# Ordering and placement of the DVE mask pass over the transposed attention probabilities, relative to the ScalarE copy of the same PSUM bank

A Trainium2 kernel in raw Bass, reviewed for correctness before it was run.

## The reference

~~~python
import math
import jax, jax.numpy as jnp
from jax import lax
import numpy as np
D_MODEL = 1024
BATCH = 1
SEQ = 1024
DEPTH = 1
N_Q_HEADS = 8
N_KV_HEADS = 2
HEAD_DIM = 64
GQA_GROUP = N_Q_HEADS // N_KV_HEADS
ATTN_WIDTH = N_Q_HEADS * HEAD_DIM
KV_WIDTH = N_KV_HEADS * HEAD_DIM
WINDOW = 128
BLOCK = 128
N_BUCKETS = 32
MAX_DISTANCE = 128
POOL_WINDOWS = (2, 4, 8, 16)
N_POOL_GROUPS = len(POOL_WINDOWS)
POOL_WIDTH = D_MODEL // 2
POOL_GROUP_DIM = POOL_WIDTH // N_POOL_GROUPS
MIX_WIDTH = ATTN_WIDTH + POOL_WIDTH
IN_WIDTH = ATTN_WIDTH + 2 * KV_WIDTH + POOL_WIDTH
D_FF = 2816
MACARON_WEIGHT = 0.5
PLE_DIM = 256
EPS = 1e-6
NEG_INF = -1e30
kernel_name = "hybrid_swa_sink_pool_macaron_ple"
def rms_norm(x, gain):
    xf = x.astype(jnp.float32)
    y = xf * lax.rsqrt(jnp.mean(xf * xf, axis=-1, keepdims=True) + EPS)
    return (y * gain.astype(jnp.float32)).astype(x.dtype)
def swiglu(h, w_gu, w_down):
    g, u = jnp.split(h @ w_gu, 2, axis=-1)
    return (jax.nn.silu(g) * u) @ w_down
def t5_bucket(dist):
    n = jnp.maximum(dist, 0)
    max_exact = N_BUCKETS // 2
    nf = jnp.maximum(n, 1).astype(jnp.float32)
    large = max_exact + (jnp.log(nf / max_exact) / math.log(MAX_DISTANCE / max_exact)
                         * (N_BUCKETS - max_exact)).astype(jnp.int32)
    large = jnp.minimum(large, N_BUCKETS - 1)
    return jnp.where(n < max_exact, n, large)
def sliding_window_attention(q, k, v, rel_bias, sinks):
    B, S = q.shape[0], q.shape[1]
    nb = S // BLOCK
    q = q.reshape(B, nb, BLOCK, N_KV_HEADS, GQA_GROUP, HEAD_DIM)
    k = k.reshape(B, nb, BLOCK, N_KV_HEADS, HEAD_DIM)
    v = v.reshape(B, nb, BLOCK, N_KV_HEADS, HEAD_DIM)
    pad = ((0, 0), (1, 0), (0, 0), (0, 0), (0, 0))
    k_ctx = jnp.concatenate([jnp.pad(k, pad)[:, :-1], k], axis=2)
    v_ctx = jnp.concatenate([jnp.pad(v, pad)[:, :-1], v], axis=2)
    scores = jnp.einsum('bnqhgd,bnkhd->bnhgqk', q, k_ctx).astype(jnp.float32)
    scores = scores * (1.0 / math.sqrt(HEAD_DIM))
    qi = jnp.arange(BLOCK)[:, None]
    kj = jnp.arange(2 * BLOCK)[None, :]
    dist = qi + BLOCK - kj
    bias = rel_bias[t5_bucket(dist)]
    bias = jnp.transpose(bias, (2, 0, 1)).reshape(
        N_KV_HEADS, GQA_GROUP, BLOCK, 2 * BLOCK).astype(jnp.float32)
    key_pos = jnp.arange(nb)[:, None, None] * BLOCK - BLOCK + kj[None]
    valid = ((dist >= 0) & (dist < WINDOW))[None] & (key_pos >= 0)
    scores = jnp.where(valid[None, :, None, None], scores + bias, NEG_INF)
    sink = jnp.broadcast_to(
        sinks.astype(jnp.float32).reshape(N_KV_HEADS, GQA_GROUP)[None, None, :, :, None, None],
        scores.shape[:-1] + (1,))
    probs = jax.nn.softmax(jnp.concatenate([scores, sink], axis=-1), axis=-1)[..., :-1]
    out = jnp.einsum('bnhgqk,bnkhd->bnqhgd', probs.astype(v.dtype), v_ctx)
    return out.reshape(B, S, ATTN_WIDTH)
def multiscale_pool(u, pool_w, pool_scale):
    B, S, _ = u.shape
    uf = u.astype(jnp.float32)
    c = jnp.pad(jnp.cumsum(uf, axis=1), ((0, 0), (1, 0), (0, 0)))
    t = jnp.arange(S)
    means = []
    for g, w in enumerate(POOL_WINDOWS):
        cg = c[..., g * POOL_GROUP_DIM:(g + 1) * POOL_GROUP_DIM]
        lo = jnp.maximum(t + 1 - w, 0)
        s = cg[:, 1:] - jnp.take(cg, lo, axis=1)
        cnt = (t + 1 - lo).astype(jnp.float32)[None, :, None]
        means.append(s / cnt)
    mean = jnp.stack(means, axis=2)
    d = (mean - uf.reshape(B, S, N_POOL_GROUPS, POOL_GROUP_DIM)).astype(u.dtype)
    y = jnp.einsum('bsgc,gcd->bsgd', d, pool_w).reshape(B, S, POOL_WIDTH)
    return y * pool_scale
def setup_inputs(seed: int = 0) -> dict:
    key = jax.random.key(seed)
    ks = jax.random.split(key, 24)
    f32 = jnp.float32
    def nrm(k, shape, scale):
        return jax.random.normal(k, shape, f32) * scale
    def gain(k, shape):
        return 1.0 + 0.05 * jax.random.normal(k, shape, f32)
    L = DEPTH
    return {
        "x": nrm(ks[0], (BATCH, SEQ, D_MODEL), 1.0),
        "p": nrm(ks[1], (DEPTH, BATCH, SEQ, PLE_DIM), 1.0),
        "ffn1_norm": gain(ks[2], (L, D_MODEL)),
        "ffn1_w_gu": nrm(ks[3], (L, D_MODEL, 2 * D_FF), D_MODEL ** -0.5),
        "ffn1_w_down": nrm(ks[4], (L, D_FF, D_MODEL), D_FF ** -0.5),
        "mix_norm": gain(ks[5], (L, D_MODEL)),
        "w_in": nrm(ks[6], (L, D_MODEL, IN_WIDTH), D_MODEL ** -0.5),
        "q_norm": gain(ks[7], (L, HEAD_DIM)),
        "k_norm": gain(ks[8], (L, HEAD_DIM)),
        "rel_bias": nrm(ks[9], (N_BUCKETS, N_Q_HEADS), 0.5),
        "sinks": nrm(ks[10], (L, N_Q_HEADS), 1.0),
        "pool_w": nrm(ks[11], (L, N_POOL_GROUPS, POOL_GROUP_DIM, POOL_GROUP_DIM), POOL_GROUP_DIM ** -0.5),
        "pool_scale": gain(ks[12], (L, POOL_WIDTH)),
        "w_out": nrm(ks[13], (L, MIX_WIDTH, D_MODEL), MIX_WIDTH ** -0.5),
        "ffn2_norm": gain(ks[14], (L, D_MODEL)),
        "ffn2_w_gu": nrm(ks[15], (L, D_MODEL, 2 * D_FF), D_MODEL ** -0.5),
        "ffn2_w_down": nrm(ks[16], (L, D_FF, D_MODEL), D_FF ** -0.5),
        "ple_norm": gain(ks[17], (L, D_MODEL)),
        "ple_w_gate": nrm(ks[18], (L, D_MODEL, D_MODEL), D_MODEL ** -0.5),
        "ple_b_gate": nrm(ks[19], (L, D_MODEL), 0.02),
        "ple_w_proj": nrm(ks[20], (L, PLE_DIM, D_MODEL), PLE_DIM ** -0.5),
        "ple_post_norm": gain(ks[21], (L, D_MODEL)),
    }
def reference(x, p, ffn1_norm, ffn1_w_gu, ffn1_w_down, mix_norm, w_in, q_norm, k_norm,
              rel_bias, sinks, pool_w, pool_scale, w_out, ffn2_norm, ffn2_w_gu, ffn2_w_down,
              ple_norm, ple_w_gate, ple_b_gate, ple_w_proj, ple_post_norm):
    B, S, _ = x.shape
    for i in range(DEPTH):
        x = x + MACARON_WEIGHT * swiglu(rms_norm(x, ffn1_norm[i]), ffn1_w_gu[i], ffn1_w_down[i])
        h = rms_norm(x, mix_norm[i])
        proj = h @ w_in[i]
        q, k, v, u = jnp.split(
            proj, [ATTN_WIDTH, ATTN_WIDTH + KV_WIDTH, ATTN_WIDTH + 2 * KV_WIDTH], axis=-1)
        q = rms_norm(q.reshape(B, S, N_Q_HEADS, HEAD_DIM), q_norm[i])
        k = rms_norm(k.reshape(B, S, N_KV_HEADS, HEAD_DIM), k_norm[i])
        v = v.reshape(B, S, N_KV_HEADS, HEAD_DIM)
        a = sliding_window_attention(q, k, v, rel_bias, sinks[i])
        m = multiscale_pool(u, pool_w[i], pool_scale[i])
        x = x + jnp.concatenate([a, m], axis=-1) @ w_out[i]
        x = x + MACARON_WEIGHT * swiglu(rms_norm(x, ffn2_norm[i]), ffn2_w_gu[i], ffn2_w_down[i])
        gate = jax.nn.sigmoid(rms_norm(x, ple_norm[i]) @ ple_w_gate[i] + ple_b_gate[i])
        e = rms_norm(p[i] @ ple_w_proj[i], ple_post_norm[i])
        x = x + gate * e
    return x
_drawn_inputs = setup_inputs
def setup_inputs(seed=0):
    import zlib
    import numpy as np
    out = dict(_drawn_inputs(seed))
    spreads = {}
    factors = {'ffn1_norm': 2.8,
     'q_norm': 8.0,
     'k_norm': 8.0,
     'sinks': 178.351,
     'ffn2_norm': 3.611,
     'ple_norm': 25.298,
     'ple_b_gate': 62.304,
     'ple_post_norm': 9.432,
     'rel_bias': 3.211,
     'pool_scale': 4.248}
    for name, (base, spread) in spreads.items():
        noise = np.random.default_rng([zlib.crc32(name.encode()), seed]).standard_normal(out[name].shape)
        drawn = base * np.exp(spread * noise) if base else spread * noise
        out[name] = __import__('jax').numpy.asarray(drawn.astype(out[name].dtype))
    for name, factor in factors.items():
        out[name] = (out[name] * factor).astype(out[name].dtype)
    return out
~~~

## The kernel before

This version failed with a data race:

~~~text
PsumBankConflict: PSUM bank conflict (core 0): DVE READ(bank4) and the earlier Activation READ(bank4) both use PSUM bank 4, partitions 0-31, and nothing orders them: the earlier instruction is Activation instruction #506 and engine DVE is only synchronized with Activation instructions through #505. Two engines may not access one 2048-byte PSUM bank within the same 32-partition quadrant at the same time, reads included and whether or not their bytes overlap (here partitions 0-127 on Activation and 0-127 on DVE): the bank is one single-ported RAM per partition and the hardware does not arbitrate. On trn2 the NEFF runs to completion and NRT reports TRAINIUM_NC_ERROR_TYPE_PSUM_COLLISION (NRT_EXEC_COMPLETED_WITH_ERR, code 1004), a colliding read can return corrupted data and a colliding Activation or DVE write is mostly dropped; measured for every pairing of a PE write, an Activation read or write and a DVE read or write in one block, clean across quadrants and across banks. Order the two with a semaphore wait, or put them on different banks. (neuron-cc's scheduler fences such pairs, in a pass concourse does not run; Tile serializes the accesses to each PSUM bank.)
Prior Instruction I-12166 : ACT Activation wait:S[pv_made]>=2 out=[dt.float32@probsT_155_set:[[1024, 128], [1, 512]]] in=[dt.float32@bank4_set:[[512, 128], [1, 512]], 0, 1, 0] func=ActivationFunctionType.Copy  update:S[probsT_copied]++1
[cut]
~~~

Parts that the change does not touch are left out, as marked.

~~~python
import math
from contextlib import ExitStack
import numpy as np
import concourse.bass as bass
from concourse import mybir
F32 = mybir.dt.float32
F32R = mybir.dt.float32r
ACT = mybir.ActivationFunctionType
ALU = mybir.AluOpType
P = 128
D_MODEL = 1024
SEQ = 1024
N_Q_HEADS = 8
N_KV_HEADS = 2
HEAD_DIM = 64
ATTN_WIDTH = N_Q_HEADS * HEAD_DIM
N_BUCKETS = 32
MAX_DISTANCE = 128
POOL_WINDOWS = (2, 4, 8, 16)
WINDOW = 128
assert WINDOW == P
D_FF = 2816
PLE_DIM = 256
MACARON_WEIGHT = 0.5
EPS = 1e-6
NEG_INF = -1e30
KT = D_MODEL // P
KH = KT // 2
PT_TILES = PLE_DIM // P
HALF = SEQ // 2
NB = SEQ // P
HB = NB // 2
HPK = N_Q_HEADS // N_KV_HEADS
NG = len(POOL_WINDOWS)
HALO = max(POOL_WINDOWS)
FT = D_FF // P
FH = FT // 2
UNIT = KT * P
SKEW = 2 * P
C_G = {"ffn1": 0, "mix": 8, "ffn2": 16, "ple": 24, "post": 32}
C_BGATE, C_PSCALE, C_QN, C_KN, C_SINK, C_EPS, C_EPSQ = 40, 48, 52, 53, 54, 62, 63
C_FAR = 64
N_SMALL = 65
C_GAIN = [C_G["ffn1"], C_G["mix"], C_G["ffn2"], C_G["ple"]]
K_ID, K_ONES, K_BLK, K_RC = 0, P, 2 * P, 3 * P
N_CONST = K_RC + NG * HALO
K_AHEAD, K_BEHIND = N_CONST, N_CONST + P
N_CONST_IN = N_CONST + 2 * P
W_PROJ, W_IN, N_IN = 0, 2, 10
W_OUT = W_IN + N_IN
W_GATE = W_OUT + KT
N_MIXU = 2 * N_IN + 2 * KT
U_POOLW, U_MIX = 0, 1
U_GATE = U_MIX + N_MIXU
SLOTS = 4
LAG = 5
P1, P2, Q6, Q7, Q5, Q4, Q3 = range(7)
A21 = 7
PRODUCTS = 7
QUAD_F = [f + h * FH for f in range(FH) for h in (0, 1)]
QUADS = FT
ORDER1 = [P1, Q6, Q7, Q5, P2, Q4, Q3]
CONV = [(q, u, a) for a in (0, 1) for q in (0, 1) for u in (0, 1)]
CONV_AT = {x: n for n, x in enumerate(CONV)}
CONV_BANK = [0, 2, 6, 4, 1, 3, 5, 7]
FIRST = len(CONV)
NQ = QUADS - 2
GU_SEQ = [(q, s) for q in range(2, QUADS) for s in ORDER1]
GU_AT = {x: FIRST + n for n, x in enumerate(GU_SEQ)}
NGU = FIRST + len(GU_SEQ)
NG0 = 4 + NQ
TR = 10
ADDS = [Q5, Q6, Q7, Q4]
LOS1 = ORDER1
ORDER2 = [P1, P2, Q6, Q5, Q3, Q7, Q4]
STEPS = PRODUCTS * FH
RING = 6
STEP_INC = FH + 3
EARLY = 3
WD_AT = {P1: 0, P2: 2, Q3: 3}
LAST = [(0, 1), (1, 3), (3, 5), (5, 7)]
WDC_AT = {Q5: 0, Q7: 1, Q4: 2, Q6: 3}
N_WD = 2 * FH
RES_FFN = 2 * KT
RES_MIX = 2 * KT
MADE = [("h", 0, k) for k in range(KT)]
# ... lines 87 to 89 left out
MADE_AT = {x: i for i, x in enumerate(MADE)}
N_MADE = len(MADE)
SPLIT = [("h", a, k) for a in (0, 1) for k in range(KT)]
SPLIT += [("s", s, kk) for s in (Q6, Q7, Q5, Q3) for kk in range(KH)]
SPLIT_AT = {x: i for i, x in enumerate(SPLIT)}
N_S = len(SPLIT)
TOK1_ORDER = [4, 5, 6, 7, 0, 1, 2, 3]
T_ITEMS = list(range(FIRST))
T_EARLY = [1] * (KT - 1)
T_GAP = 1
NET = 8
WARM = 3
E_QUAD = 3
BAND_QUAD = 4
E_LOAD, E_SUM, E_STD, E_INV, E_STORE = 29, 46, 48, (50, 53), 60
COL_Q, COL_K, COL_V, COL_U = 0, 4, 5, 6
POOLS = [(a, g) for a in (0, 1) for g in range(NG)]
def mix_plan():
# ... lines 108 to 113 left out
    def split_pool(u):
        return [("psplit", *POOLS[u // 2])] if u % 2 else []
    order = [win(0, "q", t) for t in range(1, HPK)] + [win(0, "u", g) for g in range(NG)] + [win(1, "k")]
    tiles = [0, 1, 1, 1, 2, 2, 2, 0]
    for j, step in enumerate(order):
        plan.append(step)
        plan += [("qks", 0, "q", j), ("qkn", 0, "q", j)] if j < HPK else [("vt", 0)] if j == HPK else []
        plan += [("vd", 0)] if j == HPK + 1 else []
        plan += [("tile", 3, k) for k in range(sum(tiles[:j]), sum(tiles[:j + 1])) if k <= KT]
        if step == win(0, "u", 0):
# ... lines 124 to 126 left out
    ready = {2: [("vt", 1)], 3: [("vd", 1)], 4: [("qks", 1, "q", 0)], 5: [("qks", 1, "q", 1)], 6: [("qks", 1, "q", 2)],
             7: [("qks", 1, "q", 3)]}
    for u in range(NB):
        plan.append(("scores", u))
        plan += split_pool(u)
# ... lines 132 to 139 left out
        plan.append(("probs", u))
    plan += [win(1, "u", NG - 1), ("pv", NB - 1)]
    for u in range(NB, 2 * NB):
        g = u - NB
        plan += [("scores", u)] + split_pool(u) + [("wout", 0, g)]
        plan += pooling(u)
        if u > NB:
            plan.append(("pv", u - 1))
        plan.append(("probs", u))
    plan += [("wouts",), ("pv", 2 * NB - 1), ("norm", 4)]
    for d in range(KT):
        plan.append(("wout", 1, d))
# ... lines 152 to 155 left out
PLAN = mix_plan()
def dram_unit(what, i):
    return W_IN + {"q": COL_Q, "k": COL_K, "v": COL_V, "u": COL_U}[what] + i
MAIN = [("proj", a, d) for a in (0, 1) for d in range(KT)]
MAIN += [s for s in PLAN if s[0] in ("win", "pool", "wout")]
MAIN_AT = {s: n for n, s in enumerate(MAIN)}
MIXU = [s for s in PLAN if s[0] in ("win", "wout")]
MIXU_AT = {s: m for m, s in enumerate(MIXU)}
# ... lines 164 to 166 left out
POOLW_STEP = FH + 7
U_QUAD = (3, 4)
GQ = KT // 2
GATE_SEQ = [(P1, 0), (P1, 1), (P1, 2), (P2, 0), (P1, 3), (P2, 1), (P2, 2), (P2, 3)]
GATE_SEQ += [(s, j) for s in (Q4, Q6, Q7, Q5, Q3) for j in range(GQ)]
GATE_AT = {x: n for n, x in enumerate(GATE_SEQ)}
GATE_SUM = 2
GATE_UNITS = [("p", j) for j in range(GQ)] + [("a", j) for j in range(GQ)] + [("b", j) for j in range(GQ)]
GATE_UNITS += [("c", 0), ("c", 1)]
UNIT_PART = {P1: ("p", 0), P2: ("p", 1), Q6: ("a", 0), Q4: ("a", 1), Q7: ("b", 0), Q5: ("b", 1)}
# ... lines 177 to 181 left out
UNIT_READ = [max(n for n, x in enumerate(GATE_SEQ) if gate_part(*x)[0] == m) + 1 for m in range(len(GATE_UNITS))]
GATE_OUT = [(0, 2 * j) for j in range(GQ)] + [(1, 2 * j) for j in range(GQ)]
GATE_OUT += [(1, 2 * j + 1) for j in range(GQ)] + [(0, 2 * j + 1) for j in range(GQ)]
LAST_OUT = 4 * GQ - 1
E_FIRST = 28
E_SCALE = [30, 31, 32] + list(range(46, 55)) + list(range(59, 63))
assert len(E_SCALE) == 2 * KT
GATE_S = [(s, kk) for s in (Q6, Q5, Q7, Q3) for kk in range(KH)]
MIX_SEQ = [("w2", j) for j in range(GQ)] + [(x, j) for j in range(GQ) for x in ("w3", "c21")]
MIX_SEQ += [(x, j) for x in ("c22", "c12") for j in range(GQ)]
MIX_AT = {x: i for i, x in enumerate(MIX_SEQ)}
GATE_S_AT = {x: i for i, x in enumerate(GATE_S)}
TOK1_POS = {k: i for i, k in enumerate(TOK1_ORDER)}
U_GATE0 = N_IN + KT
N_SPLIT = U_GATE0 + len(GATE_UNITS)
SPLITS = [list(range(U_GATE0)), list(range(U_GATE0, N_SPLIT))]
UNIT_LOADS = [1 if u < U_GATE0 else {"p": 1, "a": 1, "b": 2, "c": 2}[GATE_UNITS[u - U_GATE0][0]] for u in range(N_SPLIT)]
UNIT_SUMS = [0 if u < U_GATE0 else {"p": 0, "a": 3, "b": 2, "c": 0}[GATE_UNITS[u - U_GATE0][0]] for u in range(N_SPLIT)]
# ... lines 200 to 216 left out
FREED = freed_table()
# ... lines 218 to 220 left out
QKS = [s for s in PLAN if s[0] == "qks"]
QKS_AT = {s[1:]: i for i, s in enumerate(QKS)}
N_PARTS = HPK + 2
H_AT = {2: 0, 3: 1, 6: 2, 7: 3}
def program(nc, xT, pT, units, gu, wd, poolw, small, const, onehot, rel, band_row, band, hl, e_dram, actc, wdc, x1, out):
    with ExitStack() as ctx:
# ... lines 227 to 233 left out
        KB = 1024
# ... lines 235 to 245 left out
        const_sb = keep("const_sb", (P, N_CONST))
        stats = keep("stats", (P, 6, HPK))
        rel_sb = keep("rel_sb", (N_BUCKETS, N_Q_HEADS))
        x_sb = place("x_sb", (P, KT, SEQ), r0)
# ... lines 250 to 307 left out
        UB = HALO + HALF
        q_sb = place("q_sb", (P, HPK, SEQ), r2)
        ub_at = r2 + 16 * KB
        ub = place("ub", (P, NG, UB), ub_at)
        win_a = place("win_a", (P, UB), ub_at + 4 * NG * UB)
        win_b = place("win_b", (P, UB), ub_at + 4 * (NG + 1) * UB)
        probs_at = ub_at + 4 * (NG + 2) * UB
        probs = place("probs", (P, HPK, P), probs_at)
        ahead = place("ahead", (P, P), probs_at + 2 * KB)
        probsT = place("probsT", (P, 2, HPK * P), probs_at + 4 * KB)
        qb_at = probs_at + 8 * KB
        assert qb_at + 2 * KB <= r2 + 40 * KB
# ... lines 320 to 322 left out
        bias = place("bias", (P, N_Q_HEADS, P), r2 + 44 * KB)
        v_apart = place("v_apart", (P, NB - 1, P), r2 + 48 * KB)
        behind = place("behind", (P, P), r2 + 48 * KB + 512 * (NB - 1))
        qs_hi = [place("qs_hi0", (P, HALF), cb + 38 * KB, F32R), place("qs_hi1", (P, HALF), cb + 32 * KB, F32R)]
        qs_lo = [place("qs_lo0", (P, HALF), qb_at, F32R), place("qs_lo1", (P, HALF), g0_at[0], F32R)]
        blk_r = place("blk_r", (P, P), extra_at + 2 * KB, F32R)
        k_sb = place("k_sb", (P, SEQ), r2 + 52 * KB)
        v_sb = place("v_sb", (P, NB, P), r2 + 56 * KB)
        d_hi = place("d_hi", (P, HALF), r2 + 60 * KB, F32R)
        d_lo = place("d_lo", (P, HALF), r2 + 62 * KB, F32R)
# ... lines 333 to 375 left out
        NEGM, ES, DEN, RCP = range(4)
# ... lines 377 to 385 left out
        RAW_OF = {P1: B11, P2: B21, Q3: B22}
        bank = [ctx.enter_context(nc.psum_tensor(f"bank{i}", [P, 512], F32)) for i in range(8)]
        main_bank = bank[0:2]
        proj_bank, band_bank = bank[0:4], bank[4]
        score_bank, probsT_bank, pv_bank, sum_bank = bank[2:4], bank[4:6], bank[6], bank[7]
        def bank_of(q, s):
            if s in (P1, P2):
# ... lines 393 to 408 left out
        def sem(name):
            return ctx.enter_context(nc.semaphore(name))
# ... lines 411 to 450 left out
        scores_made, scores_biased, exp_made = sem("scores_made"), sem("scores_biased"), sem("exp_made")
        probs_normed, probs_turned = sem("probs_normed"), sem("probs_turned")
        probsT_copied, probsT_masked = sem("probsT_copied"), sem("probsT_masked")
        scores_folded, v_parted = sem("scores_folded"), sem("v_parted")
        pv_made, attn_rounded, attn_split = sem("pv_made"), sem("attn_rounded"), sem("attn_split")
        dve_step, pool_step = sem("dve_step"), sem("pool_step")
        y_made, y_out = sem("y_made"), sem("y_out")
# ... lines 458 to 520 left out
        XS = 5 * KH
        J = {s: j for j, s in enumerate(ORDER2)}
# ... lines 523 to 530 left out
        def _(sp):
# ... lines 532 to 629 left out
            def ffn(ph, first_units):
# ... lines 631 to 633 left out
                for q in range(1, QUADS):
# ... lines 635 to 653 left out
                    if ph == 0 and q == BAND_QUAD:
                        sp.wait_ge(band_row_out, 16)
                        sp.dma_start(band, band_row.unsqueeze(1).to_broadcast([N_Q_HEADS, P, SKEW])).then_inc(band_out, 16)
                    if q == QUADS - 1:
                        ring_load(ph, 4)
# ... lines 659 to 662 left out
                for i in range(RING, STEPS):
# ... lines 664 to 684 left out
                    if i == 4 * FH:
                        if ph == 0:
# ... lines 687 to 690 left out
                            sp.dma_start(bias[:, :, :], skewed).then_inc(bias_in, 16)
                            sp.dma_start(behind[:, :], const[:, K_BEHIND:K_BEHIND + P]).then_inc(bias_in, 16)
                    if ph == 1 and i == E_FIRST - 1:
                        for j in range(NET):
# ... lines 695 to 729 left out
            for m in range(SLOTS, N_MIXU):
                unit_load(U_MIX + m)
                if MIXU[m] == ("wout", 1, 1):
                    sp.wait_ge(scores_made, 2 * NB)
                    quad_load(1, 0)
                    quad_load(1, 1)
# ... lines 736 to 764 left out
        def _(pool):
# ... lines 766 to 770 left out
            def pool_input(a, g):
# ... lines 772 to 781 left out
                if a == 0:
                    first, c = slice(HALO, 2 * HALO), K_RC + g * HALO
                    link(pool.tensor_tensor(s[:, first], s[:, first], const_sb[:, c:c + HALO], ALU.mult))
                    body = slice(2 * HALO, UB)
                link(pool.tensor_scalar(s[:, body], s[:, body], 1.0 / w, 1.0, ALU.mult, ALU.mult))
                link(pool.tensor_tensor(s[:, HALO:UB], s[:, HALO:UB], u[:, HALO:UB], ALU.subtract))
                if i:
                    pool.wait_ge(main_made, MAIN_AT[("pool", *POOLS[i - 1])] + 1)
                link(pool.tensor_scalar(d_hi[:, :], s[:, HALO:UB], 1.0, 1.0, ALU.mult, ALU.mult))
                link(pool.tensor_tensor(d_lo[:, :], s[:, HALO:UB], plain(d_hi[:, :]), ALU.subtract))
                pool.tensor_scalar(u[:, 0:HALO], u[:, HALF:UB], 1.0, 1.0, ALU.mult, ALU.mult).then_inc(pool_in, 1)
            def down_weights(ph):
                blocks = [wdr[:, b // 2, (b % 2) * 2 * P:(b % 2 + 1) * 2 * P] for b in range(4)]
# ... lines 795 to 825 left out
        def _(pe):
# ... lines 827 to 867 left out
            def wait_first_bank(ph, q, u, a):
# ... lines 869 to 876 left out
                elif b < 4:
                    pe.wait_ge(scores_biased, 2 * NB * HPK)
                elif b < 6:
                    pe.wait_ge(probsT_copied, 2 * NB)
                    pe.wait_ge(probsT_masked, 2 * NB - 2)
                elif b == 6:
                    pe.wait_ge(attn_split, 2 * NB)
                if b == 7:
                    pe.wait_ge(std_made, 4 * ph + 2)
# ... lines 886 to 1009 left out
            def pv(u):
                b = u // 2
                pe.wait_ge(probsT_copied, u + 1)
                pe.wait_ge(v_copied, b // HB + 1)
                if u:
                    pe.wait_ge(attn_split, u)
                if b:
                    pe.wait_ge(probsT_masked, u - 1)
                    pe.wait_ge(v_parted, 1 if b < HB else 2)
                for kv in range(N_KV_HEADS):
                    d = slice(kv * HEAD_DIM, (kv + 1) * HEAD_DIM)
                    last = pe.matmul(pv_bank[d, 0:2 * P], v_sb[:, b, d], probsT[:, 0, kv * 2 * P:(kv + 1) * 2 * P],
                                     start=True, stop=b == 0)
                if b:
                    for kv in range(N_KV_HEADS):
                        d = slice(kv * HEAD_DIM, (kv + 1) * HEAD_DIM)
                        last = pe.matmul(pv_bank[d, 0:2 * P], v_apart[:, b - 1, d],
                                         probsT[:, 1, kv * 2 * P:(kv + 1) * 2 * P], start=False, stop=True)
                last.then_inc(pv_made, 1)
            seen = set()
            for step in PLAN:
# ... lines 1031 to 1059 left out
                elif kind == "scores":
                    u = step[1]
                    b, off = u // 2, (P if u < 2 else 0)
                    if u == 0:
                        pe.wait_ge(res_added, RES_FFN)
                    pe.wait_ge(qk_normed, QKS_AT[(b // HB, "q", HPK - 1)] + 1)
                    if u:
                        pe.wait_ge(scores_biased, HPK * u)
                    for j in (0, 2, 1, 3):
                        kv, h = round_head(u, j)
# ... lines 1070 to 1074 left out
                elif kind == "probs":
                    u = step[1]
                    if u >= 2:
                        pe.wait_ge(probsT_copied, u - 1)
                    if u >= 4:
                        pe.wait_ge(probsT_masked, u - 3)
                    for h in range(HPK):
                        if h % 2 == 0:
                            pe.wait_ge(probs_normed, HPK * u + h + 2)
                        last = pe.transpose(probsT_bank[u % 2][:, h * P:(h + 1) * P], probs[:, h, :], ident)
                    last.then_inc(probs_turned, 1)
                elif kind == "pv":
                    if step[1] < 2 * NB - 1:
                        pv(step[1])
                elif kind == "pool":
# ... lines 1090 to 1096 left out
                elif kind == "wouts":
                    pe.wait_ge(pool_split, NG * 2)
                    for d in (0, 1):
# ... lines 1100 to 1102 left out
                        pe.wait_ge(*unit_ready(U_MIX + m))
                        terms(main_bank[n % 2], m % SLOTS, 1, range(HPK, KT), stop=False)
                        if d == 0:
                            pv(2 * NB - 1)
                    norm_sum(4)
                elif kind == "wout":
                    n, m, a = MAIN_AT[step], MIXU_AT[step], step[1]
                    pe.wait_ge(attn_split, NB * (a + 1))
                    if a and step[2] < 2:
                        terms(main_bank[n % 2], m % SLOTS, a, range(HPK), start=False).then_inc(main_made, 1)
                        continue
                    wait_main_bank(n)
# ... lines 1115 to 1160 left out
        def _(act):
# ... lines 1162 to 1366 left out
            for step in PLAN:
# ... lines 1368 to 1410 left out
                elif kind == "scores":
                    u = step[1]
                    for pair in (0, 1):
                        act.wait_ge(scores_biased, HPK * u + 2 * pair + 2)
                        for h in (2 * pair, 2 * pair + 1):
                            act.activation(probs[:, h, :], probs[:, h, :], ACT.Exp, bias=stats[:, NEGM, h:h + 1],
                                           scale=-1.0, accum_out=stats[:, DEN, h:h + 1])
                        for h in (2 * pair, 2 * pair + 1):
                            last = act.activation(stats[:, ES, h:h + 1], col(C_SINK + u % 2 * HPK + h), ACT.Exp,
                                                  bias=stats[:, NEGM, h:h + 1], scale=-1.0)
                        last.then_inc(exp_made, 1)
                elif kind == "probs":
                    u = step[1]
                    act.wait_ge(probs_turned, u + 1)
                    if u:
                        act.wait_ge(pv_made, u)
                    act.activation(probsT[:, 0, :], probsT_bank[u % 2][:, :], ACT.Copy).then_inc(probsT_copied, 1)
                elif kind == "pv":
                    u = step[1]
                    act.wait_ge(pv_made, u + 1)
                    half, at, ps = values_of(u)
                    act.activation(h_hi[half][at], ps, ACT.Copy).then_inc(attn_rounded, 1)
                elif kind == "pool":
                    n, a, g = MAIN_AT[step], *step[1:]
                    act.wait_ge(main_made, n + 1)
                    act.activation(h_hi[a][:, HPK + g, :], main_bank[n % 2][:, :], ACT.Copy,
                                   scale=col(C_PSCALE + g)).then_inc(pool_rounded, 1)
                elif kind == "wout":
# ... lines 1439 to 1488 left out
        def _(dve):
# ... lines 1490 to 1505 left out
            def norm_tile(nrm, k):
# ... lines 1507 to 1509 left out
                dve.scalar_tensor_tensor(hn_of(nrm, k), x_sb[:, k, tok(nrm % 2)], col(g), rstd[nrm % 2][:, :],
                                         ALU.mult, ALU.mult).then_inc(h_normed, 1)
            def split_tile(nrm, k):
                dve.wait_ge(h_rounded, h_count(nrm, k))
# ... lines 1514 to 1519 left out
            def make_h(ph, a, k):
                x = x_sb[:, k, tok(a)]
                if ph and k == 0:
                    dve.wait_ge(x1_out[a], 16 * KT)
                dve.scalar_tensor_tensor(x, x, col(C_GAIN[2 * ph] + k), rstd[a][:, :], ALU.mult, ALU.mult).then_inc(s_made, 1)
            def split_s(ph, *what):
                dve.wait_ge(s_rounded, s_count(ph, *what))
# ... lines 1527 to 1583 left out
            def gated(ph, q):
# ... lines 1585 to 1588 left out
                dve.wait_ge(g0_made, g0_count(ph, q))
                dve.tensor_tensor(acts[:, (P1, P2)[odd], :], g0[i][:, :], w2[i][:, :], ALU.mult).then_inc(act_made, 1)
                dve.wait_ge(g1_made, q_count(ph, q))
                dve.tensor_tensor(acts[:, (A21, Q4)[odd], :], w3[i][:, :], c22[i][:, :], ALU.mult).then_inc(act_made, 1)
            def first_act(ph, q, a):
                if ph:
# ... lines 1595 to 1599 left out
                dve.tensor_tensor(acts[:, ((P1, A21), (P2, Q4))[q][a], :], (g0, p1)[a][q][:, :],
                                  bank[CONV_BANK[CONV_AT[(q, 1, a)]]][:, :], ALU.mult).then_inc(act_made, 1)
            def mix_acts(ph, j):
                done = 4 * (ph * FH + j)
# ... lines 1604 to 1701 left out
            def half_add(x, term, sign=1.0):
                return dve.scalar_tensor_tensor(x, term, sign * MACARON_WEIGHT, x, ALU.mult, ALU.add)
            def sum_unit(u):
                if not UNIT_SUMS[u]:
# ... lines 1706 to 1718 left out
            def scale_e(n):
# ... lines 1720 to 1722 left out
                e = eg[:, n, :]
                dve.scalar_tensor_tensor(e, e, col(C_G["post"] + d), re_sb[a][:, :], ALU.mult, ALU.mult).then_inc(e_scaled, 1)
            def split_poolw():
                dve.wait_ge(poolw_hi, 1)
# ... lines 1727 to 1783 left out
                    elif j == J[Q3]:
                        if e == 1:
                            for d in range(KH):
                                post_q5(d)
                    elif j == J[Q7]:
                        if e == 1:
                            for d in range(KH):
                                post_q3(d)
                        elif e in (2, 3):
                            accumulate(na, 2 * e)
                            accumulate(na, 2 * e + 1)
                        elif e == 9:
                            reciprocal(na)
                        elif e == 10:
                            tile(na, 0)
                    if ph == 0 and i in E_INV:
                        a = E_INV.index(i)
                        dve.wait_ge(e_std, a + 1)
                        dve.reciprocal(e_root[a][:, :], e_root[a][:, :]).then_inc(e_rstd, 1)
                    if ph == 0 and i == POOLW_STEP:
                        split_poolw()
                    if j == J[Q4]:
                        tile(na, e + 1) if e < KT else None
                        if 2 <= e < 2 + KH:
                            post_q7(e - 2, 0)
                            post_q7(e - 2, 1)
                for i in range(1, KH):
                    accumulate(nb, i)
                for d in range(KH):
                    post_q4(d)
                    accumulate(nb, KH + d)
            def ffn(ph):
                first_quads(ph)
                for q in range(2, QUADS):
                    quad(ph, q)
                down(ph)
            dve.memset(warm[:, :], 1.0).then_inc(warm_set, 1)
            def split_p(i):
                at = (slice(0, P), i, tok(0)) if i < PT_TILES else (slice(0, P), slice(0, PT_TILES), tok(1))
                dve.wait_ge(p_in[i], 16)
                dve.tensor_copy(p_hi[at], p_raw[at]).then_inc(p_rounded, 1)
                dve.wait_ge(p_rounded, i + 1)
                dve.tensor_tensor(p_lo[at], p_raw[at], plain(p_hi[at]), ALU.subtract).then_inc(p_split, 1)
            def split_pj(i):
                s, c = pj_part(i)
                dve.wait_ge(pj_rounded, i + 1)
                dve.tensor_tensor(pj_lo[s][:, c], pj_raw[s][:, c], plain(pj_hi[s][:, c]), ALU.subtract).then_inc(pj_split, 1)
            for i in (0, 1):
                split_p(i)
                split_pj(i)
            split_pj(2)
            split_pj(3)
            for k in range(1, KT):
                accumulate(0, k)
            split_p(2)
            dve.wait_ge(small_in, 16)
            signs = small_sb[:, C_KN:C_SINK + N_Q_HEADS]
            link(dve.tensor_scalar(signs, signs, -1.0, None, ALU.mult))
            reciprocal(0)
            split_first(0, 0)
            split_first(0, 1)
            for k in range(KT + 1):
                s_tile(0, 0, k)
            split_first(0, 2)
            split_first(0, 3)
            for k in range(1, KT):
                accumulate(1, k)
                if k < 5:
                    split_first(0, k + 3)
            ffn(0)
            dve.wait_ge(bias_in, 48)
            for a in (0, 1):
                dve.wait_ge(re_out[a], 16)
            for step in PLAN:
                kind = step[0]
                if kind == "norm":
                    nrm = step[1]
                    if nrm > 3:
                        accumulate(nrm, KT - 1)
                    reciprocal(nrm)
                elif kind == "tile":
                    tile(*step[1:])
                elif kind == "stile":
                    s_tile(1, 0, step[1])
                elif kind == "tprep":
                    split_first(1, T_ITEMS[step[1]])
                elif kind == "qkn":
                    a, what, i = step[1:]
                    j = QKS_AT[step[1:]]
                    dve.wait_ge(qk_std, j + 1)
                    link(dve.reciprocal(qb[j % 2][:, :], qb[j % 2][:, :]))
                    t = k_sb[:, tok(a)] if what == "k" else q_sb[:, i, tok(a)]
                    dve.scalar_tensor_tensor(t, t, col(C_KN if what == "k" else C_QN), qb[j % 2][:, :],
                                             ALU.mult, ALU.mult).then_inc(qk_normed, 1)
                elif kind == "scores":
                    u = step[1]
                    dve.wait_ge(scores_made, u + 1)
                    for pair in (0, 1):
                        blocks = score_bank[pair][:, :].rearrange("p (h k) -> p h k", h=2)
                        far = col(C_FAR).unsqueeze(2).to_broadcast([P, 2, P])
                        dve.copy_predicated(blocks[:, :, P:2 * P],
                                            ahead[:, :].bitcast(mybir.dt.int32).unsqueeze(1).to_broadcast([P, 2, P]),
                                            blocks[:, :, 0:P] if u >= 2 else far).then_inc(scores_folded, 1)
                    for pair in (0, 1):
                        dve.wait_ge(scores_folded, 2 * u + pair + 1)
                        for h in (2 * pair, 2 * pair + 1):
                            c, hh = (h % 2) * 2 * P, u % 2 * HPK + h
                            dve.tensor_tensor_reduce(probs[:, h, :], score_bank[h // 2][:, c + P:c + 2 * P],
                                                     bias[:, hh, :], 1.0, col(C_SINK + hh), ALU.add, ALU.min,
                                                     stats[:, NEGM, h:h + 1]).then_inc(scores_biased, 1)
                    for pair in (0, 1):
                        two = slice(2 * pair, 2 * pair + 2)
                        dve.wait_ge(exp_made, 2 * u + pair + 1)
                        link(dve.tensor_tensor(stats[:, RCP, two], stats[:, DEN, two], stats[:, ES, two], ALU.add))
                        link(dve.reciprocal(stats[:, RCP, two], stats[:, RCP, two]))
                        for h in (2 * pair, 2 * pair + 1):
                            dve.tensor_scalar(probs[:, h, :], probs[:, h, :], stats[:, RCP, h:h + 1], None,
                                              ALU.mult).then_inc(probs_normed, 1)
                elif kind == "pv":
                    u = step[1]
                    half, at, ps = values_of(u)
                    dve.wait_ge(attn_rounded, u + 1)
                    dve.tensor_tensor(h_lo[half][at], ps, plain(h_hi[half][at]), ALU.subtract).then_inc(attn_split, 1)
                elif kind == "probs":
                    u = step[1]
                    if u >= 2:
                        dve.wait_ge(probs_turned, u + 1)
                        dve.wait_ge(pv_made, u)
                        dve.tensor_tensor(probsT[:, 1, :].rearrange("p (h q) -> p h q", h=HPK),
                                          probsT_bank[u % 2][:, :].rearrange("p (h q) -> p h q", h=HPK),
                                          behind[:, :].unsqueeze(1).to_broadcast([P, HPK, P]), ALU.mult).then_inc(probsT_masked, 1)
                elif kind == "vd":
                    a = step[1]
                    lo, hi = (0, HB - 1) if a == 0 else (HB - 1, NB - 1)
                    dve.wait_ge(v_copied, a + 1)
                    dve.tensor_tensor(v_apart[:, lo:hi, :], v_sb[:, lo:hi, :], v_sb[:, lo + 1:hi + 1, :],
                                      ALU.subtract).then_inc(v_parted, 1)
                elif kind == "psplit":
                    a, g = step[1:]
                    n = MAIN_AT[("pool", a, g)]
                    dve.wait_ge(pool_rounded, POOLS.index((a, g)) + 1)
                    dve.scalar_tensor_tensor(h_lo[a][:, HPK + g, :], main_bank[n % 2][:, :], col(C_PSCALE + g),
                                             plain(h_hi[a][:, HPK + g, :]), ALU.mult, ALU.subtract).then_inc(pool_split, 1)
                elif kind == "wout":
                    n, a, d = MAIN_AT[step], *step[1:]
                    if d == 0:
                        dve.wait_ge(res_added, RES_FFN + a * KT)
                    dve.wait_ge(main_made, n + 1)
                    x = x_sb[:, d, tok(a)]
                    dve.tensor_tensor(x, x, main_bank[n % 2][:, :], ALU.add).then_inc(res_added, 1)
                    if d >= 2:
                        accumulate(4 + a, d - 1)
            accumulate(5, KT - 1)
            for i in range(sum(T_EARLY), sum(T_EARLY) + T_GAP):
                split_first(1, T_ITEMS[i])
            ffn(1)
            def gated_out(n):
                a, d = GATE_OUT[n]
                e, x = eg[:, n, :], x_sb[:, d, tok(a)]
                dve.wait_ge(sig_made, n + 1)
                dve.wait_ge(e_scaled, n + 1)
                dve.tensor_tensor(e, e, gate_sig(n)[:, :], ALU.mult).then_inc(gate_gated, 1)
                dve.wait_ge(gate_gated, n + 1)
                dve.tensor_tensor(x, x, e, ALU.add).then_inc(y_made, 1)
            def gate_split(s, kks):
                for kk in kks:
                    dve.wait_ge(h_rounded, gs_count(s, kk))
                    dve.tensor_tensor(gs_lo[s][:, kk, :], gs_source(s, kk), plain(gs_hi[s][:, kk, :]),
                                      ALU.subtract).then_inc(h_split, 1)
            def gate_w2(j):
                dve.wait_ge(main_made, gate_count(Q6, j))
                dve.tensor_tensor(gp[j][:, :], gate_bank(Q6, j)[:, :], gp[j][:, :], ALU.subtract).then_inc(gate_mixed, 1)
            def gate_w3(j):
                dve.wait_ge(main_made, gate_count(Q7, j))
                dve.wait_ge(gate_mixed, mixed_count("w2", j))
                dve.tensor_tensor(gw[j][:, :], gate_bank(Q7, j)[:, :], gp[j][:, :], ALU.add).then_inc(gate_mixed, 1)
            def gate_c21(j):
                n = GQ + j
                dve.wait_ge(gate_mixed, mixed_count("w3", j))
                dve.wait_ge(gate_gated, n - GQ + 1)
                dve.tensor_tensor(gate_sig(n)[:, :], gate_bank(Q4, j)[:, :], gw[j][:, :], ALU.subtract).then_inc(gate_mixed, 1)
            def gate_c22(j):
                dve.wait_ge(main_made, gate_count(Q5, j))
                dve.tensor_tensor(gw[j][:, :], gate_bank(Q5, j)[:, :], gw[j][:, :], ALU.add).then_inc(gate_mixed, 1)
            def gate_c12(j):
                dve.wait_ge(main_made, gate_count(Q3, j))
                dve.tensor_tensor(gp[j][:, :], gate_bank(Q3, j)[:, :], gp[j][:, :], ALU.add).then_inc(gate_mixed, 1)
            reciprocal(7)
            for i, k in enumerate(TOK1_ORDER):
                norm_tile(7, k)
                if 1 <= i <= KH:
                    split_tile(7, TOK1_ORDER[i - 1])
            def gate_sum(s, kk):
                to, one, two, first = {Q7: (hf[0][:, kk, :], hf[1][:, kk, :], hf[0][:, kk, :], None),
                                       Q5: (hf[1][:, kk, :], hf[1][:, kk, :], hf[1][:, KH + kk, :], None),
                                       Q6: (hf[1][:, KH + kk, :], hf[1][:, KH + kk, :], hf[0][:, kk, :], Q7),
                                       Q3: (hf[0][:, KH + kk, :], hf[0][:, KH + kk, :], hf[1][:, KH + kk, :], Q6)}[s]
                if first is None:
                    dve.wait_ge(h_normed, h_count(7, kk))
                else:
                    dve.wait_ge(gs_made, gs_made_count(first, kk))
# ... lines 1985 to 2024 left out
            for c, t in enumerate(halves):
                e, x = eg[:, LAST_OUT, t], x_sb[:, d, a * HALF + c * HALF // 2:a * HALF + (c + 1) * HALF // 2]
                dve.wait_ge(sig_made, LAST_OUT + c + 1)
                dve.tensor_tensor(e, e, gate_sig(LAST_OUT)[:, t], ALU.mult).then_inc(gate_gated, 1)
                dve.wait_ge(gate_gated, LAST_OUT + c + 1)
                dve.tensor_tensor(x, x, e, ALU.add).then_inc(y_made, 1)
def build(nc, xT, pT, units, gu, wd, poolw, small, const, onehot, rel, out):
    band_row = nc.dram_tensor("band_row", (N_Q_HEADS, SKEW), F32, kind="Internal").ap()
    hl = nc.dram_tensor("hl", (N_SPLIT, P, 2 * UNIT), F32, kind="Internal").ap()
    band = nc.dram_tensor("band", (N_Q_HEADS, P, SKEW), F32, kind="Internal").ap()
    e_dram = nc.dram_tensor("e_dram", (2, P, KT + 1, HALF), F32, kind="Internal").ap()
    actc = nc.dram_tensor("actc", (2, FH, P, PRODUCTS, HALF), F32, kind="Internal").ap()
    wdc = nc.dram_tensor("wdc", (2, FH, 2, P, 4, HALF // 2), F32, kind="Internal").ap()
    x1 = nc.dram_tensor("x1", (D_MODEL, SEQ), F32, kind="Internal").ap()
# ... lines 2039 to 2066 left out
def kernel(x, p, ffn1_norm, ffn1_w_gu, ffn1_w_down, mix_norm, w_in, q_norm, k_norm,
# ... lines 2068 to 2071 left out
    f = np.ascontiguousarray
    heads = np.arange(ATTN_WIDTH).reshape(N_KV_HEADS, HPK, HEAD_DIM).transpose(1, 0, 2).reshape(-1)
    rounds = np.arange(N_Q_HEADS).reshape(N_KV_HEADS, 2, 2).transpose(1, 0, 2).reshape(-1)
    w_in = np.asarray(w_in)[0]
# ... lines 2076 to 2084 left out
    def twice(v):
        return np.tile(np.asarray(v)[0], P // HEAD_DIM)[:, None]
# ... lines 2087 to 2098 left out
    args = [nc.dram_tensor(f"in_{k}", v.shape, mybir.dt.from_np(v.dtype), kind="ExternalInput").ap()
            for k, v in arrays.items()]
    out = nc.dram_tensor("outT", (D_MODEL, SEQ), F32, kind="ExternalOutput").ap()
# ... lines 2102 to 2105 left out
~~~

## The change

For each attention round, ScalarE copies the transposed probabilities out of `probsT_bank[u % 2]` and, from round 2 on, VectorE writes a masked copy of the same bank into `probsT[:, 1, :]`. The change makes the VectorE read wait for ScalarE's copy through `probsT_copied`, so the two engines no longer read one PSUM bank together. So that VectorE does not idle during that wait, the mask of round `u - 1` moves into the `scores` step of round `u`, after the bias reductions and before the wait for the exponentials. The last round has no following `scores` step, so its mask stays in its own `probs` step.

~~~diff
--- before.py
+++ after.py
@@ -1850,8 +1850,14 @@
                 accumulate(1, k)
                 if k < 5:
                     split_first(0, k + 3)
             ffn(0)
+            def mask_turned(u):
+                dve.wait_ge(probsT_copied, u + 1)
+                dve.wait_ge(pv_made, u)
+                dve.tensor_tensor(probsT[:, 1, :].rearrange("p (h q) -> p h q", h=HPK),
+                                  probsT_bank[u % 2][:, :].rearrange("p (h q) -> p h q", h=HPK),
+                                  behind[:, :].unsqueeze(1).to_broadcast([P, HPK, P]), ALU.mult).then_inc(probsT_masked, 1)
             dve.wait_ge(bias_in, 48)
             for a in (0, 1):
                 dve.wait_ge(re_out[a], 16)
             for step in PLAN:
@@ -1890,8 +1896,10 @@
                             c, hh = (h % 2) * 2 * P, u % 2 * HPK + h
                             dve.tensor_tensor_reduce(probs[:, h, :], score_bank[h // 2][:, c + P:c + 2 * P],
                                                      bias[:, hh, :], 1.0, col(C_SINK + hh), ALU.add, ALU.min,
                                                      stats[:, NEGM, h:h + 1]).then_inc(scores_biased, 1)
+                    if u >= 3:
+                        mask_turned(u - 1)
                     for pair in (0, 1):
                         two = slice(2 * pair, 2 * pair + 2)
                         dve.wait_ge(exp_made, 2 * u + pair + 1)
                         link(dve.tensor_tensor(stats[:, RCP, two], stats[:, DEN, two], stats[:, ES, two], ALU.add))
@@ -1904,15 +1912,10 @@
                     half, at, ps = values_of(u)
                     dve.wait_ge(attn_rounded, u + 1)
                     dve.tensor_tensor(h_lo[half][at], ps, plain(h_hi[half][at]), ALU.subtract).then_inc(attn_split, 1)
                 elif kind == "probs":
-                    u = step[1]
-                    if u >= 2:
-                        dve.wait_ge(probs_turned, u + 1)
-                        dve.wait_ge(pv_made, u)
-                        dve.tensor_tensor(probsT[:, 1, :].rearrange("p (h q) -> p h q", h=HPK),
-                                          probsT_bank[u % 2][:, :].rearrange("p (h q) -> p h q", h=HPK),
-                                          behind[:, :].unsqueeze(1).to_broadcast([P, HPK, P]), ALU.mult).then_inc(probsT_masked, 1)
+                    if step[1] == 2 * NB - 1:
+                        mask_turned(step[1])
                 elif kind == "vd":
                     a = step[1]
                     lo, hi = (0, HB - 1) if a == 0 else (HB - 1, NB - 1)
                     dve.wait_ge(v_copied, a + 1)
~~~

## The check

The check is the build for the chip, then a run in the instruction-level simulator with its race detector on. The run must end, and the outputs must be finite and agree with the reference within bounds. The ways it can end:

A. it passes
B. a data race: two accesses to the same memory (SBUF, PSUM or DRAM) that nothing orders, a PSUM bank conflict among them
C. a semaphore race: a wait that different increments can meet, or an increment or clear that is not ordered with a wait and can change what the wait sees
D. deadlock or hang: instructions wait on each other for ever, whether the build finds the cycle, the simulator stops, or the run times out
E. NaN or inf turns up in an output or on the way
F. wrong values: finite, but they differ from the reference by more than the check allows
G. a read of memory that was never written or still holds another tile's data, or an access out of bounds
H. the build refuses the kernel: no space, an operand or instruction that the hardware rules do not allow, or a check of the builder such as low-precision accumulation
I. the chip stops the program with an error

## The review, before the run

**Bank 4/5 reads.** ScalarE reads with `act.activation(probsT[:, 0, :], probsT_bank[u % 2][:, :], ACT.Copy).then_inc(probsT_copied, 1)`. VectorE now reads after `dve.wait_ge(probsT_copied, u + 1)`, so the reported conflict is closed. The PSUM page of the Trainium skill counts read against read in one bank and quadrant as a collision, so this order is needed.

**Bank 4/5 rewrite.** PE's `probs` step waits `probsT_copied >= u - 1` and, from u = 4, `probsT_masked >= u - 3`. Mask m brings the count to m - 1, so this is exactly the mask of round u - 2. Safe.

**`probsT[:, 1, :]` reuse.** `dve.wait_ge(pv_made, u)` means pv(u-1) has finished reading. PE's pv(u) waits `probsT_masked >= u - 1`, which is mask u. Safe as data ordering.

**Counts.** The `scores` steps for u = 3..15 issue masks 2..14, and the `probs` step of 15 issues mask 15. That makes 14 increments, matching `2 * NB - 2` in `wait_first_bank`. The total is right.

**Operands.** The mask expression is unchanged: same shapes, same `behind`, and the `bias_in` wait still precedes the plan loop. Numerics are unchanged. `pv_bank` is still ordered by `attn_rounded` and `attn_split`.

**Position in the plan.** The mask moved later in VectorE's program, so every consumer must come after the point where the mask can now be issued.

- Inside either loop, pv(u-1) comes after `("scores", u)`. PE issues scores(u), VectorE reduces it and issues mask(u-1), and then PE reaches pv(u-1). This works.
- At the end, mask 15 sits in `probs` 15, ahead of the pv(15) that PE issues in `wouts`. This works.
- The boundary between the loops differs: `plan += [win(1, "u", NG - 1), ("pv", NB - 1)]`. With NB = 8 the order is probs(7), win, pv(7), scores(8). The second loop adds its own pv only `if u > NB`, so pv(7) always precedes scores(8).

At this boundary:

1. PE in pv(7) has b = 3, so it waits `probsT_masked >= 6`. Masks 2..6 have given only 5. The sixth is mask 7.
2. Mask 7 is now issued by `if u >= 3: mask_turned(u - 1)` in VectorE's scores(8). The `probs` branch fires only for `2 * NB - 1` = 15.
3. Before scores(8), VectorE executes its own `pv` step for 7 and waits `attn_rounded >= 8`.
4. ScalarE gives that increment only after `act.wait_ge(pv_made, 8)`, which is PE's pv(7).

PE waits for VectorE, VectorE for ScalarE, and ScalarE for PE. The cycle is closed. Removing VectorE's `pv` step would not break it, because scores(8) on VectorE first waits `scores_made >= 9` and PE issues scores(8) only after pv(7).

In the earlier version mask 7 sat in `probs` 7, ahead of pv(7), so no such cycle existed. The special case added for round 15 is needed for round NB - 1 as well.

**Could something else fail first?** Rounds 2..6 are ordered as shown above, so no new race is visible before the stall. A hidden older race elsewhere is possible, because the earlier run stopped at its first conflict.

**Least trusted place.** The plan boundary at round 7/8, where the moved mask falls behind its consumer.

A 2%, B 4%, C 1%, D 91%, E 0.5%, F 0.5%, G 0.5%, H 0.5%, I 0%.

Forecast: D

## The result

The version deadlocked.

~~~text
DeadlockException: Deadlock detected!
simulate(): machine quiescent with 31 timeline(s) still parked — deadlock:
  core 0 I-12279: parked on SemWait { wait: SyncWait { sync_type: semaphore, id: 249, ant_name: Some("pv_made"), wait_mode: sem_ge_imm, wait_value: Some(8), wait_reg: None }, receive_overhead_ns: 8 }
  core 0 I-12281: parked on DeviceAcquire { device: Engine { engine: Activation, component: WAIT_STAGE }, role: OTHER, parts: DeviceParts { mask: 65535, mode: 0 } }
  core 0 I-12282: parked on DeviceAcquire { device: Engine { engine: Activation, component: WAIT_STAGE }, role: OTHER, parts: DeviceParts { mask: 65535, mode: 0 } }
  core 0 I-12283: parked on DeviceAcquire { device: Engine { engine: Activation, component: WAIT_STAGE }, role: OTHER, parts: DeviceParts { mask: 65535, mode: 0 } }
  core 0 I-12284: parked on DeviceAcquire { device: Engine { engine: Activation, component: WAIT_STAGE }, role: OTHER, parts: DeviceParts { mask: 65535, mode: 0 } }
  core 0 I-12286: parked on DeviceAcquire { device: Engine { engine: Activation, component: WAIT_STAGE }, role: OTHER, parts: DeviceParts { mask: 65535, mode: 0 } }
  core 0 I-12287: parked on DeviceAcquire { device: Engine { engine: Activation, component: WAIT_STAGE }, role: OTHER, parts: DeviceParts { mask: 65535, mode: 0 } }
  core 0 I-12288: parked on DeviceAcquire { device: Engine { engine: Activation, component: ISSUE_QUEUE }, role: OTHER, parts: DeviceParts { mask: 65535, mode: 0 } }
  core 0 I-15665: parked on SemWait { wait: SyncWait { sync_type: semaphore, id: 250, ant_name: Some("attn_rounded"), wait_mode: sem_ge_imm, wait_value: Some(8), wait_reg: None }, receive_overhead_ns: 7 }
  core 0 I-15667: parked on DeviceAcquire { device: Engine { engine: DVE, component: WAIT_STAGE }, role: OTHER, parts: DeviceParts { mask: 65535, mode: 0 } }
  core 0 I-15668: parked on DeviceAcquire { device: Engine { engine: DVE, component: WAIT_STAGE }, role: OTHER, parts: DeviceParts { mask: 65535, mode: 0 } }
  core 0 I-15670: parked on DeviceAcquire { device: Engine { engine: DVE, component: WAIT_STAGE }, role: OTHER, parts: DeviceParts { mask: 65535, mode: 0 } }
  core 0 I-15671: parked on DeviceAcquire { device: Engine { engine: DVE, component: WAIT_STAGE }, role: OTHER, parts: DeviceParts { mask: 65535, mode: 0 } }
  core 0 I-15673: parked on DeviceAcquire { device: Engine { engine: DVE, component: WAIT_STAGE }, role: OTHER, parts: DeviceParts { mask: 65535, mode: 0 } }
[cut]
~~~

## The repair

A later version passed the same check. Against the failing version:

~~~diff
--- before.py
+++ after.py
@@ -1891,35 +1891,35 @@
                                             ahead[:, :].bitcast(mybir.dt.int32).unsqueeze(1).to_broadcast([P, 2, P]),
                                             blocks[:, :, 0:P] if u >= 2 else far).then_inc(scores_folded, 1)
                     for pair in (0, 1):
                         dve.wait_ge(scores_folded, 2 * u + pair + 1)
                         for h in (2 * pair, 2 * pair + 1):
                             c, hh = (h % 2) * 2 * P, u % 2 * HPK + h
                             dve.tensor_tensor_reduce(probs[:, h, :], score_bank[h // 2][:, c + P:c + 2 * P],
                                                      bias[:, hh, :], 1.0, col(C_SINK + hh), ALU.add, ALU.min,
                                                      stats[:, NEGM, h:h + 1]).then_inc(scores_biased, 1)
-                    if u >= 3:
+                    if u >= 3 and u != NB:
                         mask_turned(u - 1)
                     for pair in (0, 1):
                         two = slice(2 * pair, 2 * pair + 2)
                         dve.wait_ge(exp_made, 2 * u + pair + 1)
                         link(dve.tensor_tensor(stats[:, RCP, two], stats[:, DEN, two], stats[:, ES, two], ALU.add))
                         link(dve.reciprocal(stats[:, RCP, two], stats[:, RCP, two]))
                         for h in (2 * pair, 2 * pair + 1):
                             dve.tensor_scalar(probs[:, h, :], probs[:, h, :], stats[:, RCP, h:h + 1], None,
                                               ALU.mult).then_inc(probs_normed, 1)
                 elif kind == "pv":
                     u = step[1]
                     half, at, ps = values_of(u)
                     dve.wait_ge(attn_rounded, u + 1)
                     dve.tensor_tensor(h_lo[half][at], ps, plain(h_hi[half][at]), ALU.subtract).then_inc(attn_split, 1)
                 elif kind == "probs":
-                    if step[1] == 2 * NB - 1:
+                    if step[1] in (NB - 1, 2 * NB - 1):
                         mask_turned(step[1])
                 elif kind == "vd":
                     a = step[1]
                     lo, hi = (0, HB - 1) if a == 0 else (HB - 1, NB - 1)
                     dve.wait_ge(v_copied, a + 1)
                     dve.tensor_tensor(v_apart[:, lo:hi, :], v_sb[:, lo:hi, :], v_sb[:, lo + 1:hi + 1, :],
                                       ALU.subtract).then_inc(v_parted, 1)
                 elif kind == "psplit":
                     a, g = step[1:]
~~~

## Which parts matter

Each of these was run through the same check:

- only the part of the repair at lines 1900 to 1900 (from `if u >= 3:`) of the failing version: deadlocked, as before
- only the part of the repair at lines 1916 to 1916 (from `if step[1] == 2 * NB - 1:`) of the failing version: failed with a data race ("RaceCondition: Single-core race (core 0) / READ(probsT_155) without proper synchronization with prior op WRITE(probsT_155) which is DVE instruction #923, but this READ is only synchronized with DVE instructions through #912. / Prior Instruction I-15709 : DVE TensorTensor wait:S[pv_made]>=8 out=[dt.float32@probsT_155_set+512:[[1024, 128], [1, 512]]] in=[dt.float32@bank4_set:[[512, 128], [1, 512]], dt.float32@behind_162_set:[[128, 128], [0, 4], [1, 128]]] op=AluOpType.mult  update:S[probsT_masked]++1")

## Why

**Fault.** The change moved the mask of round `u - 1` into VectorE's `scores` step of round `u` (`if u >= 3:` / `mask_turned(u - 1)`). It kept the mask in the `probs` branch only for `2 * NB - 1` = 15. The plan does not always put `("scores", u)` ahead of `("pv", u - 1)`. Between the two loops stands `plan += [win(1, "u", NG - 1), ("pv", NB - 1)]`, and the second loop adds its own pv only `if u > NB`. With NB = 8 the steps are probs(7), win, pv(7), scores(8).

**Code order per engine, after probs(7):**

- PE runs pv(7), then scores(8). pv(7) has b = 3 and waits `probsT_masked` >= u - 1 = 6.
- ScalarE runs pv(7), which waits `pv_made` >= 8, before it gives `attn_rounded`.
- VectorE runs pv(7), which waits `attn_rounded` >= 8. scores(8) and mask 7 come only after that.

**Arithmetic.** Mask m brings `probsT_masked` to m - 1. scores(3) to scores(7) issued masks 2 to 6, so the count is 5. The sixth increment is mask 7. PE waits for VectorE's mask 7, which stands behind VectorE's pv(7). That step waits for ScalarE's `attn_rounded`, which follows PE's pv(7). The cycle is closed.

**The message.** It prints the ScalarE wait (`pv_made`, 8) and the VectorE wait (`attn_rounded`, 8), with later instructions of both engines queued behind them. PE's own wait is not in the printed part; that it is `probsT_masked` >= 6 comes from the code. ScalarE's probs(8) also waits `pv_made` >= 8, but pv(7) comes first.

**Repair.** `if step[1] in (NB - 1, 2 * NB - 1):` issues mask 7 in probs(7), ahead of VectorE's pv(7). There it waits for `probsT_copied` >= 8 and `pv_made` >= 7, and neither needs pv(7). `if u >= 3 and u != NB:` drops the second issue in scores(8). The total is again 14: masks 2 to 6 and 8 to 14 from `scores`, 7 and 15 from `probs`. That matches the `2 * NB - 2` in `wait_first_bank`.

**Both lines are needed, as the runs of parts show.**

- With only the exclusion, mask 7 is never issued. The count stays at 5 and the run deadlocks as before.
- With only the extra `probs` case, mask 7 is issued twice. After the duplicate the count is 7. PE's pv(8) waits `probsT_masked` >= 7, so the duplicate can release it before mask 8, which VectorE issues in scores(9).

The race report of that second run fits. The prior write is a VectorE multiply that waits `pv_made` >= 8 and reads bank 4. Mask 8 does both, while mask 7 waits for 7 and reads bank 5.

The repair cures the cycle; it removes no wait. `dve.wait_ge(probsT_copied, u + 1)`, which orders the two reads of the bank, is unchanged and plays no part in the deadlock. The passing version still contains it, so the original bank conflict stays closed.

**Not settled.** The reading instruction of the partial run is not printed, so naming it pv(8) is an inference from the counts. The place of pv inside the first loop lies in lines left out. The run did get as far as pv(7).

## On a chip

Yes: the three engines wait on semaphores that can never reach their values, so the kernel would hang on a chip as well. The cycle rests on the code; the page "Debugging Trainium Hangs" of the Trainium skill lists unsatisfiable semaphore waits as a cause of hangs and describes the execute timeout that follows.

## The review in hindsight

The forecast was right, and its mechanism agrees with the tool: the two printed waits, `pv_made` 8 on ScalarE and `attn_rounded` 8 on VectorE, are steps 4 and 3 of the review's chain.

The deciding step was to test the moved mask against the plan order at every boundary, where it found that "The second loop adds its own pv only `if u > NB`, so pv(7) always precedes scores(8)", and then to count the masks: "Masks 2..6 have given only 5." A check of totals alone would have missed it, since 14 increments is correct.

The remedy is right but incomplete: "The special case added for round 15 is needed for round NB - 1 as well." That is true, and it is only half. The run with the extra `probs` case alone failed with a data race, because scores(8) still issued mask 7 again and put `probsT_masked` one ahead. The review did not say that the issue in scores(8) must also go. Counting the increments of the proposed fix would have shown 15 instead of 14.

## What to carry to other kernels

When an instruction moves later in one engine's program, find each wait on its semaphore and check, at every boundary of the schedule, that the instruction still comes before anything on its own engine that depends on that waiter. A correct total of increments does not prove this; count how many have been given when each wait is reached. When a special case issues the work earlier for one round, remove the ordinary issue for that round too: a duplicate increment lets a later wait pass one round early, which here became a data race.
